# A change to a kernel

A Trainium2 kernel in raw Bass. Each change is traced through the code before it is run; then its result is given, and at the end why.

## The inputs

From the reference program:

~~~python
D_MODEL = 2048
BATCH = 1
SEQ = 256
DEPTH = 2
N_MIXERS = 2
N_HEADS = 16
HEAD_DIM = D_MODEL // N_HEADS
D_FF = 4 * D_MODEL
CONV_WIDTH = 3
Q_BLOCK = 128
N_ATTN_LAYERS = (DEPTH + 1) // 2
N_CONV_LAYERS = DEPTH // 2
N_MOD = 6
DEEPNORM_ALPHA = (2.0 * DEPTH) ** 0.25
DEEPNORM_BETA = (8.0 * DEPTH) ** -0.25
LN_EPS = 1e-5
MOD_INIT_SCALE = 0.1
kernel_name = "hybrid_stickbreak_shortconv_deepnorm_adaln"
_drawn_inputs = setup_inputs
def setup_inputs(seed: int = 0) -> dict:
    key = jax.random.key(seed)
    ks = jax.random.split(key, 20)
    d, f = D_MODEL, D_FF
    nrm = jax.random.normal
    x = nrm(ks[0], (BATCH, SEQ, d), jnp.float32)
    c = nrm(ks[1], (BATCH, d), jnp.float32)
    mod_w = nrm(ks[2], (DEPTH, d, N_MOD * d), jnp.float32) * (d ** -0.5) * MOD_INIT_SCALE
    mod_b = nrm(ks[3], (DEPTH, N_MOD * d), jnp.float32) * 0.01
    ln_g = 1.0 + 0.02 * nrm(ks[4], (DEPTH, 2, d), jnp.float32)
    ln_b = 0.02 * nrm(ks[5], (DEPTH, 2, d), jnp.float32)
    v_col_scale = jnp.concatenate([jnp.ones((2 * d,), jnp.float32),
                                   jnp.full((d,), DEEPNORM_BETA, jnp.float32)])
    attn_w_qkv = nrm(ks[6], (N_ATTN_LAYERS, d, 3 * d), jnp.float32) * (d ** -0.5) * v_col_scale
    attn_w_o = nrm(ks[7], (N_ATTN_LAYERS, d, d), jnp.float32) * (d ** -0.5) * DEEPNORM_BETA
    conv_w_in = nrm(ks[8], (N_CONV_LAYERS, d, 3 * d), jnp.float32) * (d ** -0.5)
    conv_w = nrm(ks[9], (N_CONV_LAYERS, CONV_WIDTH, d), jnp.float32) * (CONV_WIDTH ** -0.5)
    conv_b = nrm(ks[10], (N_CONV_LAYERS, d), jnp.float32) * 0.01
    conv_w_out = nrm(ks[11], (N_CONV_LAYERS, d, d), jnp.float32) * (d ** -0.5) * DEEPNORM_BETA
    mlp_w1 = nrm(ks[12], (DEPTH, d, f), jnp.float32) * (d ** -0.5) * DEEPNORM_BETA
    mlp_b1 = nrm(ks[13], (DEPTH, f), jnp.float32) * 0.01
    mlp_w2 = nrm(ks[14], (DEPTH, f, d), jnp.float32) * (f ** -0.5) * DEEPNORM_BETA
    mlp_b2 = nrm(ks[15], (DEPTH, d), jnp.float32) * 0.01
    return {"x": x, "c": c, "mod_w": mod_w, "mod_b": mod_b, "ln_g": ln_g, "ln_b": ln_b,
            "attn_w_qkv": attn_w_qkv, "attn_w_o": attn_w_o,
            "conv_w_in": conv_w_in, "conv_w": conv_w, "conv_b": conv_b, "conv_w_out": conv_w_out,
            "mlp_w1": mlp_w1, "mlp_b1": mlp_b1, "mlp_w2": mlp_w2, "mlp_b2": mlp_b2}
def setup_inputs(seed=0):
    import zlib
    import numpy as np
    out = dict(_drawn_inputs(seed))
    spreads = {}
    factors = {'mod_b': 5.646, 'conv_b': 8.0, 'mlp_b1': 8.0, 'mlp_b2': 5.372}
    for name, (base, spread) in spreads.items():
        noise = np.random.default_rng([zlib.crc32(name.encode()), seed]).standard_normal(out[name].shape)
        drawn = base * np.exp(spread * noise) if base else spread * noise
        out[name] = __import__('jax').numpy.asarray(drawn.astype(out[name].dtype))
    for name, factor in factors.items():
        out[name] = (out[name] * factor).astype(out[name].dtype)
    return out
~~~

## The kernel

This version passes the check below. Parts that the changes do not touch are left out, as marked.

~~~python
from contextlib import ExitStack
import numpy as np
import concourse.bass as bass
from concourse import mybir
F32 = mybir.dt.float32
F32R = mybir.dt.float32r
ALU = mybir.AluOpType
ACT = mybir.ActivationFunctionType
P = 128
CREDIT_RAW = 8
CREDIT_SPLIT = 4
CREDIT_BANKS = 2
# ... lines 13 to 15 left out
def build_trunk(nc, x, c, mod_w, mod_b, ln_g, ln_b, attn_w_qkv, attn_w_o,
                conv_w_in, conv_w, conv_b, conv_w_out, mlp_w1, mlp_b1, mlp_w2, mlp_b2, out):
    _, T, D = x.shape
    DEPTH = mod_w.shape[0]
    FF = mlp_w1.shape[2]
    KT = D // P
    TT = T // P
    HEADS = KT
    GC = 512
    GT = GC // P
    NCH = 8
    CK = KT // NCH
    NG = D // GC
    FC = FF // D
    SLOTS = 4
# ... lines 31 to 37 left out
    W_O = 3 * NG
    W_MLP = [W_O + NG, 0]
# ... lines 40 to 43 left out
    W_TAIL = [W_O, W_CIN - NG, W_COUT, W_END - NG]
    N_CHUNKS = W_END * NCH
    S_CONV = NG * FC
    S_MLP = [0, S_CONV + 2 * NG]
    U_MLP = [0, NG * FC + 3 * NG]
    U_CIN = NG * FC
    TURN_AFTER = 0
# ... lines 51 to 59 left out
    N_VISITS = len(VISITS)
    QC = QKV * PART_CH
    BANK0 = N_VISITS - W_O
# ... lines 63 to 89 left out
    def reduced(b):
        return sum(not is_gate(i) for i in range(2, b + 1))
    def mods_written(b):
        return 2 * STARTS + sum(not is_gate(i) for i in range(STARTS, b + 1))
    def chained(i):
        if i < START_TILES:
            return i // PAIRS * PART_OPS + 2 * (i % PAIRS + 1)
        return 2 * PART_OPS + i - START_TILES + 1
    def tile_loaded(i):
        return 16 * sum(2 if s < START_TILES else 1 for s in range(i % RING, i + 1, RING))
    def block_chained(b):
        return PART_OPS * (b + 1) if b < 2 else chained(KT * b - 1)
    AHEAD = 4
    N_O, N_HEADS, N_MLP0 = W_O * NCH, W_O * NCH + SLOTS, W_MLP[0] * NCH
# ... lines 104 to 114 stand in the diff
        return PAIRS + (n - 1) * PAIRS // (LEADING - 1)
# ... lines 116 to 122 stand in the diff
    def h_highs(n, t, q):
        return n * TT * NG + H_HIGH_ORDER.index((t, q)) + 1
    def h_lows(n, t, q):
        return n * TT * NG + H_LOW_ORDER.index((t, q)) + 1
    TILES_OF = [tiles_early(n) for n in range(N_MLP0)]
    done = TILES_FIRST + N_HEAD_TILES + sum(TILES_OF)
    for n0, n1, unit in ((N_MLP0 + 8, W_TAIL[1] * NCH + 20, UNITS + SHIFT_F),
                         (W_CIN * NCH + 8, W_COUT * NCH + 20, UNITS + SCALE_F),
                         (W_MLP[1] * NCH + 12, W_MLP[1] * NCH + 160, UNITS + GATE_F)):
        first, last, free = done, block_of(unit) * KT, 0
        TILES_OF += [0] * (n0 - len(TILES_OF))
        while done < last:
            n, now = len(TILES_OF), 0
            wanted = first + (n - n0 + 1) * (last - first) / (n1 - n0)
            while n >= free and done + now < min(wanted, last) and now < 2:
                now += 1
                if (done + now) % KT == 0:
                    b = (done + now) // KT
                    late = 3 if is_gate(b) else 0
                    SUMS_AFTER[n + late], WRITE_AFTER[n + late + 4], free = b, b, n + late + 4
# ... lines 143 to 145 left out
    GATE_AT = {n: b for n, b in SUMS_AFTER.items() if is_gate(b)}
    TILE_AT = [TILES_FIRST]
    for n in range(N_CHUNKS):
        TILE_AT.append(TILE_AT[-1] + TILES_OF[n] + (N_HEAD_TILES if n == N_HEADS - 1 else 0))
# ... lines 150 to 157 left out
    with ctx:
# ... lines 159 to 171 left out
        hid_high = sb("hid_high", [P, KT, T], F32R)
        hid_low = sb("hid_low", [P, KT, T], F32R)
        y = sb("y", [P, KT, T])
        res = sb("res", [P, TT, D])
        h_high = sb("h_high", [P, KT, T], F32R)
        h_low = sb("h_low", [P, KT, T], F32R)
# ... lines 178 to 194 left out
        vec = sb("vec", [P, V_ALL])
        mod = sb("mod", [P, DEPTH * MODT])
        cond = sb("cond", [P, 2, KT])
        coef = sb("coef", [P, LNS - 1, 3, KT])
        coef0 = sb("coef0", [P, KT])
        ident = sb("ident", [P, P])
        ones = sb("ones", [P, P], F32R)
        neg_ones = sb("neg_ones", [P, P])
        neg_tri = sb("neg_tri", [P, P])
        stats = sb("stats", [P, TT, NG, 6])
        sums = sb("sums", [P, WT])
        moments = sb("moments", [P, TT, 2])
        roots = sb("roots", [P, TT, 3])
# ... lines 208 to 219 stand in the diff
        def x_in_ps(k):
            return bank[5 + k % GT // 2][:, T * (k % 2):T * (k % 2 + 1)]
        def h0_pieces(b):
            if b == 0:
                return [(slice(k, k + 1), stage[:, 0, k:k + 1]) for k in range(GT // 2)]
            return [(start_tiles(b), stage[:, 0, GT // 2:GT] if b == 1 else stage[:, (b - 1) % 2])]
        H0_PIECES = [sum(len(h0_pieces(i)) for i in range(b + 1)) for b in range(STARTS)]
        LEAD = 3
        STEPS = HEADS + 3
        c_in = sem("c_in")
        c_turned = sem("c_turned")
        small_in = sem("small_in")
        x_in = sem("x_in")
# ... lines 233 to 240 left out
        chunk_mult = sem("chunk_mult")
        banks_free = sem("banks_free")
# ... lines 243 to 254 left out
        mod_reduced = sem("mod_reduced")
# ... lines 256 to 268 left out
        att_hi, att_lo = sem("att_hi"), sem("att_lo")
# ... lines 270 to 317 left out
        def chunk_slots(n):
            if n // NCH == END and n % NCH < SLOTS:
                halves = [t[:, :, :].rearrange("p k t -> p (k t)").rearrange("p (s c n) -> p s c n", s=SLOTS, c=CK)
                          for t in (h_high, h_low)]
# ... lines 322 to 327 left out
        rows_loop = flat(stage[:, 0]).rearrange("p (t n) -> p t n", t=TT)
# ... lines 329 to 338 left out
        def _(sp_):
            mod_units = mod_rows[0].rearrange("p k (u n) -> p k u n", n=D)
            def weights(w):
                if w < W_MLP[0]:
                    return wo_rows, 0, (w - W_O) * GC
# ... lines 344 to 392 left out
            for n in range(FIRST_STEP, N_HEADS + AHEAD):
# ... lines 394 to 399 left out
            heads0 = TILE_AT[N_HEADS] - N_HEAD_TILES
            for i in range(AHEAD):
                load_chunk(N_HEADS + AHEAD + i)
                load_tiles(heads0 + i * N_HEAD_TILES // AHEAD, heads0 + (i + 1) * N_HEAD_TILES // AHEAD)
            load_tiles(TILE_AT[N_HEADS], TILE_AT[N_HEADS + AHEAD])
            for n in range(N_HEADS + 2 * AHEAD, N_CHUNKS):
# ... lines 406 to 414 left out
        def _(pool):
# ... lines 416 to 436 left out
            def step(ins):
                n_coef[0] += 1
                ins.then_inc(coefs, 1)
                pool.wait_ge(coefs, n_coef[0])
            def coefficients(n):
# ... lines 442 to 448 left out
                step(pool.tensor_scalar(k[:, SC1], mod[:, sc:sc + KT], 1.0, 1.0, ALU.add, ALU.mult))
                step(pool.tensor_tensor(k[:, A_], k[:, SC1], g, ALU.mult))
                step(pool.tensor_tensor(k[:, B_], k[:, SC1], b, ALU.mult))
                step(pool.tensor_tensor(k[:, B_], k[:, B_], mod[:, sh:sh + KT], ALU.add))
# ... lines 453 to 461 left out
        def _(act):
# ... lines 463 to 477 left out
            act.nop().then_inc(banks_free, CREDIT_BANKS)
# ... lines 479 to 481 left out
            act.activation(vec[:, 0:V_CW], bank[7][:, 0:V_CW], ACT.Copy).then_inc(turned_out, 1)
            act.activation(vec[:, V_CW:V_ALL], bank[6][:, 0:V_ALL - V_CW], ACT.Copy).then_inc(turned_out, 1)
# ... lines 484 to 498 left out
            def high(n):
                if n in GATE_AT:
                    b = GATE_AT[n]
                    act.wait_ge(mod_chain, block_chained(b))
                    if gates_split(b) > 1:
                        act.wait_ge(mod_sums, previous_gate(b) + 1)
                    act.activation(gate_high[:, :], mod_acc[:, b % 2, :], ACT.Copy).then_inc(gate_upper, 1)
                act.wait_ge(raw_in[n % NCH], n // NCH * 16 + 16)
                act.wait_ge(chunk_mult, free_after(n) + 1 + CREDIT_SPLIT)
                act.activation(chunk_slots(n)[0], raw[:, n % NCH], ACT.Copy).then_inc(high_done, 1)
            def highs(w, late=None, first=SLOTS):
                for j in range(first, NCH):
                    high(w * NCH + j)
                    if late and j == SLOTS:
                        late()
                for j in range(SLOTS):
                    high((w + 1) * NCH + j)
                act.wait_ge(chunk_mult, w * NCH + (CREDIT_SPLIT + NCH))
            def soft_log(s):
# ... lines 518 to 521 left out
                act.activation(e, z_ps[s % 4][:, 0:ZC], ACT.Abs).then_inc(att_act, 1)
# ... lines 523 to 533 left out
            def take_out(v):
                act.wait_ge(chunk_mult, LAST_CHUNK[v] + 1 + CREDIT_SPLIT)
# ... lines 536 to 539 left out
                ins.then_inc(parts_out if goes_on(v + 2) else banks_free, 1)
            def put_back(v):
# ... lines 542 to 544 left out
                ins.then_inc(banks_free, 1)
            def make_h0(b):
                act.wait_ge(cond_dve, b + 4)
                act.wait_ge(turned, 5 + max(b, 1))
                for ks, rows in h0_pieces(b):
# ... lines 550 to 553 left out
                    act.activation(h_high[:, ks, :], rows, ACT.Copy).then_inc(h0_high, 1)
            visit_at = {n + SLOTS: v for v, n in LAST_CHUNK.items()}
            high(0)
            make_h0(0)
            for n in range(1, N_O + SLOTS):
# ... lines 559 to 570 left out
                high(n)
# ... lines 572 to 575 left out
            def empty(par, dst):
                act.activation(dst(0), bank[2 * par][:, :], ACT.Copy)
                act.activation(dst(1), bank[2 * par + 1][:, :], ACT.Copy).then_inc(banks_free, 1)
            def copy_rows(par, dst):
                act.activation(dst[:, 0, :], bank[2 * par][:, :], ACT.Copy)
                act.activation(dst[:, 1, :], bank[2 * par + 1][:, :], ACT.Copy).then_inc(rows_done, 1)
            def output_high(o):
                act.wait_ge(att_o, o + 1)
                act.activation(h_high[:, o, :], o_ps[o % 2], ACT.Copy).then_inc(att_hi, 1)
            for s in range(2, HEADS + 2):
                if LEAD <= s < HEADS:
                    soft_log(s)
                a = s - 2
                act.wait_ge(att_cum, a + 1)
                if a >= 3:
                    act.wait_ge(att_o, a - 2)
# ... lines 592 to 597 stand in the diff
                i = (n * TT + t) * NG + q
                act.wait_ge(xn_turned, i + 1)
                if t:
                    act.wait_ge(h_done, h_lows(n, 0, q))
                elif n:
                    act.wait_ge(h_done, h_lows(n - 1, 1, q))
                for m in range(GT):
                    k = q * GT + m
                    ins = act.activation(turned_h(q)[:, m, :], x_ps[i % NG][:, m * P:(m + 1) * P], ACT.Identity,
                                         scale=coef[:, n, A_, k:k + 1], bias=coef[:, n, B_, k:k + 1])
                ins.then_inc(x_free, 1)
            def make_h_high(n, t, q):
                act.wait_ge(x_free, (n * TT + t) * NG + q + 1)
                act.activation(h_high[:, q * GT:(q + 1) * GT, toks(t)], turned_h(q), ACT.Copy).then_inc(h_high_done, 1)
            def make_both(n, t, q):
                make_h(n, t, q)
                make_h_high(n, t, q)
            def root(n, t):
                i = n * TT + t
                var, r = roots[:, t, 0:1], roots[:, t, 1:2]
                act.wait_ge(ln_chain, 5 * i + 2)
                act.activation(r, var, ACT.Ln).then_inc(root_act, 1)
                act.wait_ge(root_act, 2 * i + 1)
                act.activation(r, r, ACT.Exp, scale=-0.5).then_inc(root_act, 1)
# ... lines 622 to 628 stand in the diff
                for j in range(SLOTS, NCH):
                    high((w0 + NG - 1) * NCH + j)
                if n == LNS - 1:
                    root(n, 0)
                    root(n, 1)
                    return
                after = (w0 + NG) * NCH
                high(after)
                root(n, 0)
                for j in range(1, SLOTS):
                    high(after + j)
                act.wait_ge(coefs, COEF_DONE[n])
                make_both(n, 0, 0)
                make_both(n, 0, 1)
                make_h(n, 0, 2)
                root(n, 1)
                make_h_high(n, 0, 2)
                make_h(n, 0, 3)
                make_both(n, 1, 0)
                high(after + SLOTS)
                make_both(n, 1, 1)
                make_h_high(n, 0, 3)
                make_both(n, 1, 2)
                high(after + SLOTS + 1)
                make_both(n, 1, 3)
                high(after + SLOTS + 2)
                high(after + SLOTS + 3)
                load_rows(n, g_row, b_row)
            def hidden_group(layer, f, g, late):
                highs(f * (2 * NG) + g + W_MLP[layer], late, SLOTS if f or g else NCH)
                copy_rows(g % 2, rows_loop)
            def turned_hidden(layer, f, g):
# ... lines 661 to 664 left out
                for m in range(GT):
                    at = f * KT + g * GT + b1 + m
                    ins = act.activation(feat[:, m, :], bank[2 * (g % 2) + m // 2][:, T * (m % 2):T * (m % 2 + 1)],
                                         ACT.Relu, bias=vec[:, at:at + 1])
                ins.then_inc(banks_free, 1)
                act.wait_ge(banks_free, w + BANK0 + CREDIT_BANKS + 1)
# ... lines 671 to 674 left out
                act.activation(hid_high[:, g * GT:(g + 1) * GT, :], feat, ACT.Copy).then_inc(hidden_high, 1)
            def mlp(layer):
                for f in range(FC):
# ... lines 678 to 681 left out
                    if f < FC - 1:
                        for g in range(NG):
                            highs(f * (2 * NG) + g + W_MLP[layer] + NG,
                                  None if g else lambda: turned_hidden(layer, f, NG - 1))
                tail(2 * layer + 1, lambda: turned_hidden(layer, FC - 1, NG - 1))
            tail(0)
            mlp(0)
            def turned_conv(i):
                g, par = i % NG, i % 2
                act.wait_ge(rows_turned, U_CIN + i + 1)
# ... lines 692 to 696 left out
            for i in range(3 * NG):
                highs(W_CIN + i, (lambda: turned_conv(i - 1)) if i else None, SLOTS if i else NCH)
                copy_rows(i % 2, rows_loop)
                if i < NG:
                    load_later(1, i)
            tail(2, lambda: turned_conv(3 * NG - 1))
            mlp(1)
        @block.vector
        def _(dve):
# ... lines 706 to 714 left out
            def add_tiles(i0, i1):
                for i in range(i0, i1):
# ... lines 717 to 719 left out
                    if b == 0:
# ... lines 721 to 735 left out
                        continue
# ... lines 737 to 743 left out
            def write_block(b):
                dve.wait_ge(mod_sums, b + 1)
                if not is_gate(b) and b > 1:
                    for i, ps in enumerate(turned_sums(b)):
                        dve.tensor_reduce(sums[:, i * GT:(i + 1) * GT], ps[:, :].rearrange("p (m n) -> p m n", m=GT),
                                          mybir.AxisListType.X, ALU.add).then_inc(mod_reduced, 1)
                    dve.wait_ge(mod_reduced, 2 * reduced(b))
                if b < STARTS:
                    ks = start_tiles(b)
                    n = ks.stop - ks.start
                    dve.wait_ge(turned_out, 2)
                    for part, unit in ((0, SHIFT_M), (1, SCALE_M)):
                        t = unit * KT + ks.start
                        dve.tensor_tensor(mod[:, t:t + n], (sums if b > 1 else mod_ps)[:, n * part:n * (part + 1)],
                                          vec[:, V_MODB + t:V_MODB + t + n], ALU.add).then_inc(mod_done, 1)
                    dve.wait_ge(mod_done, 2 * (b + 1))
                    dve.tensor_scalar(coef0[:, ks], mod[:, t:t + n], 1.0, 1.0, ALU.add, ALU.mult
                                      ).then_inc(cond_dve, 1)
                    return
                unit, half = unit_of(b)
                if is_gate(b):
                    dve.wait_ge(gate_in, 16 * (GATES.index(unit) + 1))
                    for i in range(2):
                        row = gate_row[:, half * WIDE + i * GC:half * WIDE + (i + 1) * GC]
                        dve.tensor_tensor(row, row, gate_ps[i][:, :], ALU.add).then_inc(gate_done, 1)
                    return
                t = unit * KT + half * WT
                dve.tensor_tensor(mod[:, t:t + WT], sums[:, 0:WT], vec[:, V_MODB + t:V_MODB + t + WT],
                                  ALU.add).then_inc(mod_done, 1)
            def low_h0(b):
                pieces = h0_pieces(b)
                for i, (ks, rows) in enumerate(pieces):
                    dve.wait_ge(h0_high, H0_PIECES[b] - len(pieces) + i + 1)
                    dve.tensor_tensor(h_low[:, ks, :], rows, h_high[:, ks, :].bitcast(F32), ALU.subtract
                                      ).then_inc(h0_done, 1)
            def low(n):
                dve.wait_ge(high_done, n + 1)
                high, low_ = chunk_slots(n)
                dve.tensor_tensor(low_, raw[:, n % NCH], high.bitcast(F32), ALU.subtract).then_inc(raw_used, 1)
            def step(n):
                low(n)
                if n in GATE_AT:
                    b = GATE_AT[n]
                    dve.wait_ge(gate_upper, gates_split(b))
                    dve.tensor_tensor(gate_low[:, :], mod_acc[:, b % 2, :], gate_high[:, :].bitcast(F32), ALU.subtract
                                      ).then_inc(gate_split, 1)
                if n in WRITE_AFTER:
                    write_block(WRITE_AFTER[n])
                add_tiles(TILE_AT[n], TILE_AT[n] + TILES_OF[n])
                if n % QC == QC - 1 and n // QC + 1 < QUARTERS:
                    low_h0(n // QC + 2)
            def steps(w, between=None, late=None, late_at=SLOTS, each=None, first=SLOTS):
                for j in range(first, SLOTS + NCH):
                    if between and j == NCH:
                        between()
                    step(w * NCH + j)
                    if late and j == late_at:
                        late()
                    if each:
                        each(j - SLOTS)
            add_tiles(0, PAIRS)
            write_block(0)
            low(0)
            low_h0(0)
            for n in range(1, LEADING):
                add_tiles(start_tile(n), start_tile(n + 1))
                low(n)
            add_tiles(start_tile(LEADING), START_TILES)
            step(LEADING)
            write_block(1)
            step(LEADING + 1)
            low_h0(1)
            for n in range(LEADING + 2, N_O + 1):
                step(n)
            def softplus(s):
                dve.wait_ge(att_l, s + 1)
                if s >= 3:
                    dve.wait_ge(att_cum, s - 2)
                dve.scalar_tensor_tensor(out=sp[s % 3], in0=z_ps[s % 4][:, 0:ZC], scalar=0.0,
                                         in1=soft[s % 2], op0=ALU.max, op1=ALU.add).then_inc(att_sp, 1)
            softplus(0)
            for n in range(N_O + 1, N_O + SLOTS - 1):
                step(n)
            for s in range(1, LEAD):
                softplus(s)
            step(N_O + SLOTS - 1)
            head_tile = TILE_AT[N_HEADS] - N_HEAD_TILES
# ... lines 831 to 846 stand in the diff
                    dve.wait_ge(half_mult, n + 1)
                else:
                    dve.wait_ge(chunk_mult, w * NCH + CREDIT_SPLIT + NCH)
                dve.wait_ge(gate_done, 2 * HALVES * (n + 1))
                ins = dve.scalar_tensor_tensor(out=scaled[:, t, :], in0=gate_row[:, cols(g)], scalar=1.0,
                                               in1=bank[2 * (g % 2) + t][:, :], op0=ALU.add, op1=ALU.mult)
                if t == 0:
                    ins.then_inc(ln_tmp, 1)
                    dve.wait_ge(ln_tmp, n * NG + g + 1)
                else:
                    ins.then_inc(banks_free, 1)
                    dve.wait_ge(banks_free, BANK0 + CREDIT_BANKS + w + 1)
                rows = res[:, t, cols(g)]
                if n % 2 == 0:
                    ins = dve.scalar_tensor_tensor(out=rows, in0=rows, scalar=ALPHA, in1=scaled[:, t, :],
                                                   op0=ALU.mult, op1=ALU.add)
                else:
                    ins = dve.tensor_tensor(rows, rows, scaled[:, t, :], ALU.add)
# ... lines 865 to 867 left out
            def take_both(n, g):
                for t in range(TT):
                    take(n, g, t)
# ... lines 871 to 889 left out
            def normalise(n, t, q):
                dve.tensor_scalar(res[:, t, cols(q)], res[:, t, cols(q)], moments[:, t, 0:1], roots[:, t, 1:2],
                                  ALU.subtract, ALU.mult).then_inc(xn_done, 1)
            def low_h(n, t, q):
                dve.wait_ge(h_high_done, h_highs(n, t, q))
                hs = slice(q * GT, (q + 1) * GT)
                dve.tensor_tensor(h_low[:, hs, toks(t)], turned_h(q), h_high[:, hs, toks(t)].bitcast(F32),
                                  ALU.subtract).then_inc(h_done, 1)
            def residual(n, i):
                rows = res[:, i // HALVES % TT, i % HALVES * WIDE:(i % HALVES + 1) * WIDE]
                part = slice(i % HALVES * WIDE, (i % HALVES + 1) * WIDE)
                dve.wait_ge(rows_in, 32 * (n + 1))
                dve.wait_ge(xn_turned, (n + 1) * TT * NG)
                if i < TT * HALVES:
                    ins = dve.tensor_tensor(rows, rows, g_row[:, part], ALU.mult)
                else:
                    dve.wait_ge(res_done, 2 * TT * HALVES * n + i - TT * HALVES + 1)
                    ins = dve.tensor_tensor(rows, rows, b_row[:, part], ALU.add)
                ins.then_inc(res_done, 1)
# ... lines 909 to 915 stand in the diff
                    if j == (HELD - 1 if n < LNS - 1 else NCH - 1):
                        take_both(n, NG - 2)
                take(n, NG - 1, 0)
                if n == LNS - 1:
                    return
                after = last + NCH
                variance(n, 0)
                step(after)
                newton(n, 0)
                for q in range(NG):
                    normalise(n, 0, q)
                step(after + 1)
                step(after + 2)
                low_h(n, 0, 0)
                take(n, NG - 1, 1)
                variance(n, 1)
                low_h(n, 0, 1)
                newton(n, 1)
                for q in range(NG):
                    normalise(n, 1, q)
                step(after + 3)
                low_h(n, 1, 0)
                low_h(n, 0, 2)
                low_h(n, 1, 1)
                step(after + 4)
                low_h(n, 0, 3)
                low_h(n, 1, 2)
                step(after + 5)
                step(after + 6)
                low_h(n, 1, 3)
                step(after + 7)
            tail(0)
            def turned_hidden(layer, f, g):
                dve.wait_ge(hidden_high, f * NG + g + layer * NG * FC + 1)
                dve.tensor_tensor(hid_low[:, g * GT:(g + 1) * GT, :], feat,
                                  hid_high[:, g * GT:(g + 1) * GT, :].bitcast(F32), ALU.subtract
# ... lines 952 to 963 left out
            def up_group(layer, f, g):
# ... lines 965 to 970 left out
                steps(f * (2 * NG) + g + W_MLP[layer], None, late, SLOTS + 1, each, SLOTS if f or g else NCH)
            def down_group(layer, f, g):
                w = f * (2 * NG) + g + W_MLP[layer] + NG
                steps(w, None, None if g else lambda: turned_hidden(layer, f, NG - 1), SLOTS + 1)
                dve.wait_ge(y_in, 16 * TT * (layer + 1))
                dve.wait_ge(chunk_mult, w * NCH + CREDIT_SPLIT + NCH)
                for t in range(TT):
                    yt = y_tok[:, t, cols(g)]
                    ins = dve.tensor_tensor(yt, yt, bank[2 * (g % 2) + t][:, :], ALU.add)
                ins.then_inc(banks_free, 1)
            def mlp(layer):
# ... lines 982 to 987 left out
                tail(2 * layer + 1, lambda: turned_hidden(layer, FC - 1, NG - 1))
            mlp(0)
            def turned_conv(i):
# ... lines 991 to 993 left out
                dve.wait_ge(banks_free, w + BANK0 + CREDIT_BANKS + 1)
                if i > NG:
                    dve.wait_ge(post_done, CREDIT_STAGE + S_CONV + i - NG)
                if i >= 2 * NG:
                    hg = hid_high[:, g * GT:(g + 1) * GT, :]
# ... lines 999 to 1002 left out
                    dve.tensor_tensor(hid_low[:, g * GT:(g + 1) * GT, :], feat, hg.bitcast(F32), ALU.subtract
# ... lines 1004 to 1010 left out
                for tap in (2, 1, 0):
                    for m in range(GT):
# ... lines 1013 to 1020 left out
                        else:
                            ins = dve.scalar_tensor_tensor(out=yt, in0=src, scalar=vec[:, at:at + 1], in1=yt,
# ... lines 1023 to 1026 left out
            for i in range(3 * NG):
                steps(W_CIN + i, None, (lambda: turned_conv(i - 1)) if i else None, SLOTS + 1,
                      (lambda k: residual(1, k)) if i == 1 else None, SLOTS if i else NCH)
            tail(2, lambda: turned_conv(3 * NG - 1))
# ... lines 1031 to 1033 left out
            for t in range(TT):
# ... lines 1035 to 1039 left out
                for q in range(NG):
                    rows = res[:, t, cols(q)]
                    dve.scalar_tensor_tensor(out=rows, in0=rows, scalar=mean, in1=g_last[:, cols(q)],
                                             op0=ALU.subtract, op1=ALU.mult).then_inc(out_mean, 1)
# ... lines 1044 to 1047 left out
        def _(pe):
            pe.nop().then_inc(chunk_mult, CREDIT_SPLIT)
# ... lines 1050 to 1055 left out
            for b, n in enumerate(rows):
                dst = bank[7 if b < 3 else 6]
# ... lines 1058 to 1070 left out
            def feature_row(dsts, k, wh, wl, first, last):
                for m in range(GT):
                    c = slice(m * P, (m + 1) * P)
                    dst = dsts[m // 2][:, T * (m % 2):T * (m % 2 + 1)]
                    pe.matmul(dst, wh[:, c], h_high[:, k, :], start=first and m % 2 == 0, stop=False,
                              skip_group_check=True)
                    pe.matmul(dst, wh[:, c], h_low[:, k, :], start=False, stop=False, skip_group_check=True)
                    ins = pe.matmul(dst, wl[:, c], h_high[:, k, :], start=False, stop=last,
                                    skip_group_check=True)
                return ins
            def token_row(par, t, k, wh, wl, high, low, first, last):
                dst, c = bank[2 * par + t][:, :], slice(t * P, (t + 1) * P)
                pe.matmul(dst, high[:, k, c], wh, start=first, stop=False, skip_group_check=True)
                pe.matmul(dst, high[:, k, c], wl, start=False, stop=False, skip_group_check=True)
                return pe.matmul(dst, low[:, k, c], wh, start=False, stop=last, skip_group_check=True)
            def turn(u, par, rows):
                pe.wait_ge(rows_done, u + 1)
                for m in range(GT):
                    for t in range(TT):
                        at = T * (m % 2) + P * t
                        ins = pe.transpose(bank[2 * par + m // 2][:, at:at + P], rows[:, t, m * P:(m + 1) * P],
                                           ident[:])
                ins.then_inc(rows_turned, 1)
            def sum_mod(b):
                acc = mod_acc[:, b % 2, :]
                if is_gate(b):
                    pe.wait_ge(gate_split, gates_split(b))
                else:
                    pe.wait_ge(mod_chain, block_chained(b))
                if is_gate(b):
                    for i in range(2):
                        pe.matmul(gate_ps[i][:, :], ones[:], gate_high[:, cols(i)], start=True, stop=False)
                        ins = pe.matmul(gate_ps[i][:, :], ones[:], gate_low[:, cols(i)], start=False, stop=True)
                elif b > 1:
                    for t in range(WT):
                        dst = turned_sums(b)[t // GT][:, t % GT * P:(t % GT + 1) * P]
                        ins = pe.transpose(dst, acc[:, t * P:(t + 1) * P], ident[:])
                else:
                    for t in range(WT // 2):
                        ins = pe.matmul(mod_ps[:, t:t + 1], acc[:, t * P:(t + 1) * P], ones[:, 0:1].bitcast(F32),
                                        start=True, stop=True)
                ins.then_inc(mod_sums, 1)
            def sum_after(n):
                if n in SUMS_AFTER:
                    sum_mod(SUMS_AFTER[n])
            pe.wait_ge(consts, 6)
            def scores(s):
                z = z_ps[s % 4]
                if s >= 4:
                    pe.wait_ge(att_a, s - 3)
                pe.matmul(z[:, 0:T], k_t[:, s, 0:P], q_t[:, s, :], start=True, stop=False,
                          skip_group_check=True)
# ... lines 1123 to 1129 stand in the diff
            for n, (v, jj) in enumerate(CHUNKS):
                r, g, jjs = VISITS[v]
                if jj == jjs[0]:
                    pe.wait_ge(banks_free, v + 1)
                pe.wait_ge(raw_used, CREDIT_RAW + n + 1)
                wh, wl = w_high[:, n % SLOTS], w_low[:, n % SLOTS]
                for kk in range(CK):
                    k = CK * jj + kk
                    pe.wait_ge(h0_done, k + 1 if r == 0 and jj == 0 else H0_PIECES[r + 1])
                    begins, ends = r == 0 and k == 0, k == GT - 1
                    if g < QK:
                        ins = feature_row(start_ps(v), r * GT + k, wh[:, kk, :], wl[:, kk, :], begins, ends)
                    else:
                        for t in range(TT):
                            ins = token_row(v % 2, t, r * GT + k, wh[:, kk, :], wl[:, kk, :], h_high, h_low,
                                            begins, ends)
                ins.then_inc(chunk_mult, 1)
                if n == LEADING - 2:
                    sum_mod(1)
                sum_after(n)
# ... lines 1150 to 1155 left out
            def chunk(w, par, j, tiles, high, low):
                pe.wait_ge(raw_used, w * NCH + CREDIT_RAW + j + 1)
                wh, wl = chunk_slots(w * NCH + j)
                for kk in range(CK):
                    for t in tiles:
                        k = CK * j + kk
                        ins = token_row(par, t, k, wh[:, kk, :], wl[:, kk, :], high, low, k == 0, k == KT - 1)
                return ins
            def group(w, par, high, low, ready=None, hook=None, hook_at=TURN_AFTER):
                pe.wait_ge(banks_free, w + BANK0 + 1)
                for j in range(NCH):
                    if ready:
                        ready(j)
                    chunk(w, par, j, range(TT), high, low).then_inc(chunk_mult, 1)
                    if hook and j == hook_at:
                        hook()
                    sum_after(w * NCH + j)
            def last_group(n, par, high, low, ready=None):
                w = W_TAIL[n] + NG - 1
                pe.wait_ge(banks_free, w + BANK0 + 1)
                alone = 0 if w == END else NCH - HELD
                for j in range(alone):
                    if ready:
                        ready(j)
                    chunk(w, par, j, range(TT), high, low).then_inc(chunk_mult, 1)
                    sum_after(w * NCH + j)
                for j in range(alone, NCH):
                    if ready:
                        ready(j)
                    ins = chunk(w, par, j, (0,), high, low)
                ins.then_inc(half_mult, 1)
                for j in range(alone, NCH):
                    chunk(w, par, j, (1,), high, low).then_inc(chunk_mult, 1)
# ... lines 1189 to 1200 left out
            def first_group(n):
                w = W_TAIL[n] + NG
                pe.wait_ge(banks_free, w + BANK0 + 1)
                for t in range(TT):
                    for j in range(SLOTS):
                        pe.wait_ge(h_done, h_lows(n, t, j * CK // GT))
                        ins = chunk(w, 0, j, (t,), h_high, h_low)
                        if t:
                            ins.then_inc(chunk_mult, 1)
                        elif j == SLOTS - 2:
                            turn_xn(n, 1, range(NG))
                for j in range(SLOTS, NCH):
                    pe.wait_ge(h_done, h_lows(n, 1, j * CK // GT))
                    chunk(w, 0, j, range(TT), h_high, h_low).then_inc(chunk_mult, 1)
                    sum_after(w * NCH + j)
            def sums(a):
                z, m = z_ps[a % 4], sp[a % 3]
# ... lines 1218 to 1222 left out
            def output(o):
                dst = o_ps[o % 2]
                if o == 0:
                    pe.wait_ge(banks_free, BANK0 + CREDIT_BANKS + W_O)
                pe.wait_ge(att_am, o + 1)
                if o >= 2:
                    pe.wait_ge(att_lo, o - 1)
                pe.matmul(dst, v_tok[:, 0, o * P:(o + 1) * P], probs[:, o % 3, 0:T],
                          start=True, stop=False, skip_group_check=True)
                pe.matmul(dst[:, P:T], v_tok[:, 1, o * P:(o + 1) * P], probs[:, o % 3, T:ZC],
                          start=False, stop=True, skip_group_check=True).then_inc(att_o, 1)
            def heads(s):
                if LEAD <= s < HEADS:
                    scores(s)
                if 2 <= s < HEADS + 2:
# ... lines 1238 to 1257 stand in the diff
            def mlp(layer):
                w0, s0, u0 = W_MLP[layer], S_MLP[layer], U_MLP[layer]
                for f in range(FC):
                    wf, sf, uf = w0 + f * (2 * NG), s0 + f * NG, u0 + f * NG
                    for g in range(NG):
                        if f or g:
                            group(wf + g, g % 2, h_high, h_low, None,
                                  (lambda: turn(uf + g - 1, (g - 1) % 2, rows_loop)) if g else None)
                    def ready(j):
                        pe.wait_ge(post_done, sf + CREDIT_STAGE + CK * j // GT + 1)
                    def last_up():
                        turn(uf + NG - 1, (NG - 1) % 2, rows_loop)
# ... lines 1270 to 1283 stand in the diff
def kernel(**inputs):
    import concourse.bacc as bacc
    from concourse.bass_utils import run_bass_kernel_spmd
    nc = bacc.Bacc("TRN2", target_bir_lowering=False, num_devices=1, dynamic_dma_scratch_size=1024)
    arrays, args = {}, []
    for name in _INS:
        a = np.ascontiguousarray(inputs[name])
        arrays[f"in_{name}"] = a
        args.append(nc.dram_tensor(f"in_{name}", a.shape, mybir.dt.from_np(a.dtype), kind="ExternalInput").ap())
    shape = inputs["x"].shape
    out = nc.dram_tensor("out", shape, F32, kind="ExternalOutput").ap()
    build_trunk(nc, *args, out)
    r = run_bass_kernel_spmd(nc, [arrays], core_ids=[0])
    return r.results[0]["out"]
~~~

## The check

Each version is built for the chip and then run in the instruction-level simulator with its race detector on. The run must end, and the outputs must be finite and agree with the reference within bounds. A version can fail by a data race, a semaphore race, a deadlock, NaN or inf, wrong values, a read of memory that it has not written, or a refusal by the build. The simulator fills memory that was never written with NaN and refuses most reads of bytes that still belong to an earlier tile.

## Change 1, to the kernel above

~~~diff
--- before.py
+++ after.py
@@ -104,11 +104,14 @@
     FIRST_STEP = LEADING
     TILES_FIRST = START_TILES
     X_LOAD, X_TURN = 9, 14
-    HEAD_TILES = {s: 1 for s in range(3, 16)} | {16: 2, 17: 2, 18: 2, 19: 1}
+    HEAD_TILES = {s: 1 for s in range(3, 16)} | {s: 2 for s in (10, 12, 14, 16, 17, 18, 19)}
     N_HEAD_TILES = sum(HEAD_TILES.values())
-    HEADS_BLOCK, HEADS_SUM, HEADS_WRITE = 8, 12, 14
-    SUMS_AFTER = {18: 2, 38: 3, 52: 4, 69: 5, 82: 6, 92: 7, N_HEADS + 3: 9, N_HEADS + 20: 10}
-    WRITE_AFTER = {20: 2, 42: 3, 56: 4, 73: 5, 86: 6, 96: 7, N_HEADS + 7: 9, N_HEADS + 26: 10}
+    O_BEGINS = 6
+    O_CHUNK_AT = {O_BEGINS + 2 * j: j for j in range(NCH - 1)}
+    HIGH_AT = {O_BEGINS + 2 + 2 * j: N_HEADS + j for j in range(SLOTS)}
+    LOW_AT = {s + 1: n for s, n in HIGH_AT.items()}
+    SUMS_AFTER = {18: 2, 38: 3, 52: 4, 69: 5, 82: 6, 92: 7, N_HEADS + 2: 8, N_HEADS + 10: 9, N_HEADS + 21: 10}
+    WRITE_AFTER = {20: 2, 42: 3, 56: 4, 73: 5, 86: 6, 96: 7, N_HEADS + 5: 8, N_HEADS + 14: 9, N_HEADS + 26: 10}
     TWO_TILES = (10, 13, 16, 18, 30, 36, 42, 48, 54, 60, 66, 71, 76, 81, 86, 90)
     NO_TILES = (19, 20, 21, 22, 23)
     def start_tile(n):
@@ -116,7 +119,7 @@
     def tiles_early(n):
         if n < N_O:
             return 0 if n <= FIRST_STEP or n in NO_TILES else 2 if n in TWO_TILES else 1
-        return int(n < N_HEADS + 20)
+        return int(N_HEADS + 5 <= n < N_HEADS + 21)
     TURN_BEHIND = {5: (0,), 6: (1,), 7: (2, 3)}
     H_HIGH_ORDER = [(0, 0), (0, 1), (0, 2), (1, 0), (1, 1), (0, 3), (1, 2), (1, 3)]
     H_LOW_ORDER = [(0, 0), (0, 1), (1, 0), (0, 2), (1, 1), (0, 3), (1, 2), (1, 3)]
@@ -208,12 +211,12 @@
         SC1, A_, B_ = range(3)
         bank = [ctx.enter_context(nc.psum_tensor(f"bank{i}", [P, 512], F32)) for i in range(8)]
         mod_ps = bank[4]
-        z_ps = [bank[5], bank[0], bank[6], bank[7]]
+        z_ps = [bank[5], bank[6], bank[7], bank[4]]
         o_ps = [bank[2][:, 0:T], bank[3][:, 0:T]]
         x_ps = [bank[5], bank[6], bank[7], bank[4]]
         gate_ps = [bank[4], bank[7]]
         def turned_sums(b):
-            return bank[4], bank[1 if b == HEADS_BLOCK else 7]
+            return bank[4], bank[7]
         c_ps = bank[5][:, 0:KT]
         def start_ps(v):
             return bank[2 * (v % 2)], bank[2 * (v % 2) + 1]
@@ -592,6 +595,8 @@
                 act.activation(probs[:, a % 3, :], z_ps[a % 4][:, 0:ZC], ACT.Exp).then_inc(att_a, 1)
                 if s >= 4:
                     output_high(s - 4)
+                if s in HIGH_AT:
+                    high(HIGH_AT[s])
             for o in range(HEADS - 2, HEADS):
                 output_high(o)
             def make_h(n, t, q):
@@ -622,7 +627,7 @@
             def tail(n, before=None):
                 w0 = W_TAIL[n]
                 for g in range(NG - 1):
-                    highs(w0 + g, None if g else before)
+                    highs(w0 + g, None if g else before, SLOTS if n or g else NCH)
                     if n == LNS - 1 and g == 0:
                         act.wait_ge(mod_chain, block_chained(N_BLOCKS - 1))
                         load_rows(n, g_last, b_last)
@@ -831,16 +836,15 @@
             for s in range(LEAD, STEPS + 1):
                 if s < HEADS:
                     softplus(s)
-                if s == HEADS_WRITE:
-                    write_block(HEADS_BLOCK)
                 add_tiles(head_tile, head_tile + HEAD_TILES.get(s, 0))
                 head_tile += HEAD_TILES.get(s, 0)
                 o = s - 4
-                if o < 0:
-                    continue
-                dve.wait_ge(att_hi, o + 1)
-                dve.tensor_tensor(h_low[:, o, :], o_ps[o % 2], h_high[:, o, :].bitcast(F32),
-                                  ALU.subtract).then_inc(att_lo, 1)
+                if o >= 0:
+                    dve.wait_ge(att_hi, o + 1)
+                    dve.tensor_tensor(h_low[:, o, :], o_ps[o % 2], h_high[:, o, :].bitcast(F32),
+                                      ALU.subtract).then_inc(att_lo, 1)
+                if s in LOW_AT:
+                    step(LOW_AT[s])
             def take(n, g, t):
                 w = W_TAIL[n] + g
                 if g == NG - 1 and t == 0:
@@ -909,7 +913,8 @@
             def tail(n, before=None):
                 w0 = W_TAIL[n]
                 for g in range(NG - 1):
-                    steps(w0 + g, None, (lambda: take_both(n, g - 1)) if g else before, SLOTS if g else SLOTS + 1)
+                    steps(w0 + g, None, (lambda: take_both(n, g - 1)) if g else before, SLOTS if g else SLOTS + 1,
+                          None, SLOTS if n or g else NCH)
                 last = (w0 + NG - 1) * NCH
                 for j in range(SLOTS, NCH):
                     step(last + j)
@@ -1123,7 +1128,7 @@
                 pe.matmul(z[:, T:ZC], k_t[:, s, P:T], q_t[:, s, P:T], start=False, stop=True,
                           skip_group_check=True).then_inc(att_z, 1)
             def lead_scores():
-                pe.wait_ge(banks_free, BANK0 + CREDIT_BANKS + W_O - 1)
+                pe.wait_ge(mod_reduced, 2 * reduced(7))
                 for s in range(1, LEAD):
                     scores(s)
             sum_mod(0)
@@ -1238,20 +1243,22 @@
                     sums(s - 2)
                 if s >= 3:
                     output(s - 3)
-            for s in range(2, STEPS - 2):
-                heads(s)
-                if s == HEADS_SUM:
-                    sum_mod(HEADS_BLOCK)
             def o_ready(j):
                 pe.wait_ge(att_lo, CK * (j + 1))
-            def o_ready_first(j):
-                if j in (1, 2):
-                    heads(STEPS - 3 + j)
+            def o_chunk(j):
                 o_ready(j)
-            def tail(n, high, low, ready, first_ready, before=None):
+                chunk(W_O, 0, j, range(TT), h_high, h_low).then_inc(chunk_mult, 1)
+                sum_after(W_O * NCH + j)
+            pe.wait_ge(banks_free, W_O + BANK0 + 1)
+            for s in range(2, STEPS):
+                heads(s)
+                if s in O_CHUNK_AT:
+                    o_chunk(O_CHUNK_AT[s])
+            o_chunk(NCH - 1)
+            def tail(n, high, low, ready, before=None):
                 w0 = W_TAIL[n]
-                for g in range(NG - 1):
-                    group(w0 + g, g % 2, high, low, ready if g else first_ready, None if g else before)
+                for g in range(0 if n else 1, NG - 1):
+                    group(w0 + g, g % 2, high, low, ready, None if g else before)
                 last_group(n, (NG - 1) % 2, high, low, ready)
                 if n < LNS - 1:
                     first_group(n)
@@ -1270,14 +1277,14 @@
                     if f < FC - 1:
                         for g in range(NG):
                             group(wf + NG + g, g % 2, hid_high, hid_low, ready, None if g else last_up)
-                tail(2 * layer + 1, hid_high, hid_low, ready, ready, last_up)
-            tail(0, h_high, h_low, o_ready, o_ready_first)
+                tail(2 * layer + 1, hid_high, hid_low, ready, last_up)
+            tail(0, h_high, h_low, o_ready)
             mlp(0)
             for i in range(1, 3 * NG):
                 group(W_CIN + i, i % 2, h_high, h_low, None, lambda: turn(U_CIN + i - 1, (i - 1) % 2, rows_loop))
             def conv_ready(j):
                 pe.wait_ge(post_done, CREDIT_STAGE + S_CONV + NG + CK * j // GT + 1)
-            tail(2, hid_high, hid_low, conv_ready, conv_ready, lambda: turn(U_CIN + 3 * NG - 1, 1, rows_loop))
+            tail(2, hid_high, hid_low, conv_ready, lambda: turn(U_CIN + 3 * NG - 1, 1, rows_loop))
             mlp(1)
 _INS = ["x", "c", "mod_w", "mod_b", "ln_g", "ln_b", "attn_w_qkv", "attn_w_o", "conv_w_in", "conv_w",
         "conv_b", "conv_w_out", "mlp_w1", "mlp_b1", "mlp_w2", "mlp_b2"]
~~~

### Trace

1. The hunks in order.
 - Constants: `HEAD_TILES` grows. `HEADS_BLOCK`, `HEADS_SUM` and `HEADS_WRITE` go. `O_CHUNK_AT`, `HIGH_AT` and `LOW_AT` are new. `SUMS_AFTER` gets new entries for blocks 8, 9 and 10, `WRITE_AFTER` for blocks 8 and 9.
 - `tiles_early`: the modulation tiles added per chunk from `N_O` on.
 - `z_ps` becomes banks 5, 6, 7, 4, and `turned_sums` becomes always banks 4 and 7.
 - ACT head loop: `high(HIGH_AT[s])`. ACT `tail`: the first group starts at `NCH` for n = 0.
 - DVE head loop: `write_block(HEADS_BLOCK)` removed, `step(LOW_AT[s])` added. DVE `tail`: matching first index.
 - PE: `lead_scores` waits on `mod_reduced`. Output-projection chunks 96..102 move into the head loop, and 103 follows it. `tail` loses `first_ready` and starts at group 1 for n = 0.

2. Sizes: KT = 16, NG = 4, NCH = 8, CK = 2, W_O = 12, so `N_O` = 96, `N_HEADS` = 100, `STEPS` = 19. `O_CHUNK_AT` = {6:0, 8:1, 10:2, 12:3, 14:4, 16:5, 18:6}, and chunk 7 follows the loop. `HIGH_AT` = {8:100, 10:101, 12:102, 14:103}; `LOW_AT` = {9:100, 11:101, 13:102, 15:103}.

3. Can the interleaved chunks deadlock against the heads? Chunk j at PE step 6+2j waits `att_lo` ≥ 2j+2, so head o = 2j+1. PE issues `output(o)` at step 2j+4, and ACT and DVE split it in their step 2j+5, which needs scores and sums only from PE steps up to 2j+5. These are already issued. The ACT call `high(100)` at step 8 waits for a chunk through `free_after`, whose body is left out; with four slots that is chunk 96, multiplied at PE step 6. Chunk 100 at PE step 14 needs `raw_used` from DVE step 9. Last trip: chunk 103 needs DVE step 15. No cycle here.

4. Banks. The interleaved group has par 0, so banks 0 and 1; `z_ps` no longer holds bank 0 and `o_ps` is in 2 and 3, so its accumulation is not cleared by another start. Group 13 uses banks 2 and 3 and comes after `o_chunk(NCH - 1)`, which waits `att_lo` ≥ 16, so both `o_ps` are read out. `pe.wait_ge(banks_free, W_O + BANK0 + 1)` is count N_VISITS+1, and `output(0)` waits N_VISITS+2, both met by the visits' releases.

5. Banks 4 and 7 against `sum_mod`. Block 7 is reduced before `lead_scores` passes, by `pe.wait_ge(mod_reduced, 2 * reduced(7))`; DVE does that in `step(96)`, ahead of `softplus(0)`. Block 8 is now summed after chunk 102, at PE step 18, behind `output(15)`, whose wait `att_am` ≥ 16 comes after the last Exp out of `z_ps`. That closes.

6. Indexing of the shortened tail. ACT `highs(12, None, 8)` does no first loop, then 104..107. DVE `steps(..., None, NCH)` runs j = 8..11, again 104..107. 100..103 were done among the heads, so no chunk is skipped or doubled.

7. Tile budget. Block b ≥ 2 waits `block_chained(b)` = `chained(KT * b - 1)`, so 16b tiles must be chained: 128, 144 and 160 for blocks 8, 9 and 10.
 - Old heads: 13 + 2+2+2+1 = 20. New: 13 + 3 (steps 10, 12, 14 doubled) + 8 = 24, up by 4.
 - Old `int(n < N_HEADS + 20)` gave one tile each for n = 96..119, which is 24, because the branch begins at `N_O` = 96, not at 100. New `int(N_HEADS + 5 <= n < N_HEADS + 21)` gives n = 105..120, which is 16, down by 8.
 - Net: 44 becomes 40. Four tiles are missing from the static plan.

8. Was there slack of four? `LEADING` is left out, so its value L is bounded from the passing code. With START_TILES = 16 (block 2 then ends at tile 31), tiles through n = 95 are 16 + (95 − L) − 5 + 16 = 122 − L.
 - Old block 10 must be complete at chunk 120: 122 − L + 44 ≥ 160, so L ≤ 6. Old block 2 at chunk 18: 16 + (18 − L) + 4 ≥ 32, again L ≤ 6. Old block 9, if it is to be complete at 103: L ≤ 6.
 - At L = 6, the old plan completes block 3 at n = 37 (sum 38), block 4 at 51 (sum 52), blocks 5 and 6 at 65 and 78 (sums 69 and 82), block 7 at 91 (sum 92), block 9 at 103 (sum 103), block 10 at 119 (sum 120). The constants fit L = 6 with no spare tile for block 10. A new plan that suffices would need L ≤ 2, with which those sums would all sit several chunks late, and `// (LEADING - 1)` would divide by 1.

9. New plan at L = 6: 116 tiles after n = 95, none for 96..104 outside the heads, 140 after the heads. Block 8 (128) is ready at DVE head step 12. Block 9 (144) is ready at n = 108, before its sum at 110. Block 10 stands at 156 after n = 120, and its sum is after chunk 121 and its write at 126.

10. Do the four tiles arrive otherwise? The loop that extends `TILES_OF` starts at `n0` = `N_MLP0 + 8` = 136, and `TILES_OF` is padded with zeros before it. The tiles 156..159 are therefore added by DVE `step(136)` or later. PE at `sum_after(121)` runs `sum_mod(10)`, which waits `mod_chain` ≥ `block_chained(10)`. (`HELD` is left out; chunk 121 is j = 1 of the last group and reaches `sum_after` if `alone` ≥ 2.) If it does, PE issues no chunk 122, and DVE stops at `write_block(10)` at 126, which waits for that sum. If it does not, DVE `write_block(10)` at 126 still waits `mod_sums` ≥ 11, which nothing provides before 136. Either way the tiles lie behind the wait that needs them. That is a cycle.

11. The same shortfall makes the extending loop pass 160, so it enters `SUMS_AFTER` for b = 10 a second time; that is a consequence met later. The sync queue takes its counts from `TILE_AT` in the printed lines, so it does not supply tiles that DVE would consume sooner.

12. Weighing: the interleaving, the banks and the indices close. The tile count does not: 40 tiles are planned where 44 were, and block 10 needs tile 159 before chunk 122 while DVE adds it at chunk 136 or after. The wait is met on no schedule if LEADING is above 2, which the placement of the old sums supports. The forecast is a deadlock late in the output projection, with PE at `sum_mod(10)`.

Verdict before the run: it deadlocks (chance of passing: 6 in 100).

### Result

The version deadlocked.

~~~text
DeadlockException: Deadlock detected!
simulate(): machine quiescent with 32 timeline(s) still parked — deadlock:
  core 0 I-12854: parked on SemWait { wait: SyncWait { sync_type: semaphore, id: 133, ant_name: Some("mod_chain"), wait_mode: sem_ge_imm, wait_value: Some(178), wait_reg: None }, receive_overhead_ns: 29 }
  core 0 I-2462: parked on SemWait { wait: SyncWait { sync_type: semaphore, id: 138, ant_name: Some("mod_done"), wait_mode: sem_ge_imm, wait_value: Some(14), wait_reg: None }, receive_overhead_ns: 35 }
[cut]
~~~

## Trying a fix

Steps 7 to 10 found it. `mod_chain` 178 is `block_chained(10)`: 2·17 + 159 − 16 + 1, with likely `PART_OPS` 17. `mod_done` 14 likely awaits that block's write; the rest is cut. `tiles_early` must again plan tiles at chunks 96..99, restoring 44 without disturbing the heads.

~~~diff
--- before.py
+++ after.py
@@ -120,5 +120,5 @@
         if n < N_O:
             return 0 if n <= FIRST_STEP or n in NO_TILES else 2 if n in TWO_TILES else 1
-        return int(N_HEADS + 5 <= n < N_HEADS + 21)
+        return int(n < N_HEADS or N_HEADS + 5 <= n < N_HEADS + 21)
     TURN_BEHIND = {5: (0,), 6: (1,), 7: (2, 3)}
     H_HIGH_ORDER = [(0, 0), (0, 1), (0, 2), (1, 0), (1, 1), (0, 3), (1, 2), (1, 3)]
~~~

Four tiles at 96..99, 24 in the heads and 16 at 105..120 make 44. With `LEADING` 6, block 9 ends with the heads and block 10 at chunk 120, before its sum at 121. Its first tile at 105 follows block 8's sum at 102. The first four tiles are loaded as in the passing kernel. The remaining risk is a race that the deadlock hid in the new bank order or left-out lines; a pass is likelier. Chance of passing: 77 in 100.

The patched version passed the check.

The pass confirms that four tiles at chunks 96 to 99 end the deadlock; the patched version was not run on a chip. The patch cures the fault: it gives back the share that the change dropped there and keeps the interleaving. The "must" of the try is too strong: four more tiles in `HEAD_TILES` might also do, untested. The forecast's "are loaded as in the passing kernel" is a guess, since the loader's loop body is left out, as are `LEADING` and `START_TILES`.

## Why change 1 failed

A static plan must not place a tile that a wait counts behind an instruction that itself depends on that wait; a tile a few chunks later in the plan does no harm if DVE can still reach it. Here `sum_mod` waits `pe.wait_ge(mod_chain, block_chained(b))`. Before the change the test `int(n < N_HEADS + 20)` also served chunks 96 to 99, so with LEADING 6 the plan just met block 10's sum; after it the block's last four tiles came only from chunk 136 on, behind instructions that depend on that sum. A chip would hang too, since these are the program's own semaphore waits; the Trainium skill's page on debugging hangs lists unsatisfiable semaphore waits as a cause.

The trace in hindsight. Step 7 decided it, and steps 8 to 10 carried it to block 10; their recounts hold. LEADING 6 was inferred from the old sums, not read; step 3 rested on the left-out body of `free_after`, step 10 on the left-out `HELD`. The wait value in the message supports block 10. The pass of the patched version, with only the tile line altered, settles for the simulator the doubts of steps 3 to 6 about interleaving, banks and indices. Step 11's second entry for block 10 vanishes in the patched version if LEADING is 6: the count is then 160 when the extending loop starts.

To carry over. When a change moves work between loops that share a static schedule, recount the items delivered before each fixed consumer, including indices the old range test covered implicitly (here chunks 96 to 99 under `int(n < N_HEADS + 20)`).
